# A change to a kernel

A Trainium2 kernel in Tile. Each change is traced through the code before it is run; then its result is given, and at the end why.

## The inputs

From the reference program:

~~~python
D_MODEL = 1024
BATCH = 1
SEQ = 256
DEPTH = 2
CHUNK = 64
HEAD_DIM = 64
QBLOCK = 128
ROPE_THETA = 10000.0
EPS = 1e-6
NEG = -1e30
A_HEADS = 8
IDX_HEADS = 4
IDX_DIM = 64
IDX_TOPK_MAX = 256
B_HEADS = 8
B_PAST_CHUNKS = 8
B_REL_CLIP = 256
C_HEADS = 8
D_HEADS = 8
D_KV_HEADS = 2
D_GROUP = D_HEADS // D_KV_HEADS
D_WINDOW = 128
D_WINDOW_CHUNKS = -(-D_WINDOW // CHUNK)
D_FF = 2816
CONV_WIDTH = 3
N_EVEN = (DEPTH + 1) // 2
N_ODD = DEPTH // 2
EVEN_SPLITS = (A_HEADS * HEAD_DIM, A_HEADS * HEAD_DIM, A_HEADS * HEAD_DIM,
               IDX_HEADS * IDX_DIM, IDX_DIM, IDX_HEADS,
               B_HEADS * HEAD_DIM, B_HEADS * HEAD_DIM, B_HEADS * HEAD_DIM)
ODD_SPLITS = (C_HEADS * HEAD_DIM, C_HEADS * HEAD_DIM, C_HEADS * HEAD_DIM, C_HEADS,
              D_HEADS * HEAD_DIM, D_KV_HEADS * HEAD_DIM, D_KV_HEADS * HEAD_DIM)
EVEN_IN = sum(EVEN_SPLITS)
ODD_IN = sum(ODD_SPLITS)
EVEN_OUT = (A_HEADS + B_HEADS) * HEAD_DIM
DEPTH_2 = 1
CONV_CH = D_MODEL
CONV_K = 31
def setup_inputs(seed=0):
    out = dict(first_inputs(seed))
    for name, value in second_inputs(seed + 1).items():
        if name != "x":
            out[name + "_2"] = value
    return out
def setup_inputs(seed=0):
    import zlib
    import numpy as np
    out = dict(_drawn_inputs(seed))
    spreads = {}
    factors = {'sinks': 8.0,
     'conv_dw_b_2': 8.0,
     'conv_ln_g_2': 3.172,
     'conv_ln_b_2': 26.839,
     'delta_norm_g_2': 3.784,
     'g_pl_2': 23.722,
     'g_pl_proj_2': 9.739,
     'g_ffn_2': 2.715}
    for name, (base, spread) in spreads.items():
        noise = np.random.default_rng([zlib.crc32(name.encode()), seed]).standard_normal(out[name].shape)
        drawn = base * np.exp(spread * noise) if base else spread * noise
        out[name] = jnp.asarray(drawn.astype(out[name].dtype))
    for name, factor in factors.items():
        out[name] = (out[name] * factor).astype(out[name].dtype)
    return out
~~~

## The kernel

This version passes the check below. Parts that the changes do not touch are left out, as marked.

~~~python
from contextlib import ExitStack
import numpy as np
import concourse.bacc as _bacc
import concourse.bass as bass
import concourse.tile as tile
from concourse import mybir
from concourse._compat import with_exitstack
from concourse.bass_utils import run_bass_kernel_spmd
F32 = mybir.dt.float32
FR = mybir.dt.float32r
BF = mybir.dt.bfloat16
I32 = mybir.dt.int32
AF = mybir.ActivationFunctionType
OP = mybir.AluOpType
AX = mybir.AxisListType
PSUM = bass.MemoryType.PSUM
T = 256
D = 1024
DFF = 2816
NEG = -1e30
EPS = 1e-6
LN_EPS = 1e-5
GLU_AT = {0: (0,), 1: (1,), 2: (2,), 3: (3,)}
CONV_PE = {2: (0,), 3: (1,)}
NATIVE = ("q0", "k0", "v0", "b0", "a0", "v1", "v2", "v3")
XF, XE, XO, XL = 1, 0, 0, 1
def up_down(up, down):
    s = []
    for i in range(11):
        s += [(up, 0, 8, 256 * i, 256), (up, 0, 8, DFF + 256 * i, 256)]
    for i in range(4):
        s += [(down, k0, nk, 256 * i, 256) for k0, nk in ((0, 8), (8, 7), (15, 7))]
    return s
# ... lines 34 to 57 left out
def columns():
    off, o = {}, 0
    for n, w in (("g_mix0", 8), ("g_mix1", 8), ("g_ffn0", 8), ("g_ffn1", 8), ("g_out", 8), ("g_mix2", 8),
                 ("g_ffn2", 8), ("g_pl", 8), ("cw0", 132), ("cw1", 132), ("cb0", 44), ("cb1", 44),
                 ("dw", 248), ("dwb", 8), ("lng", 8), ("lnb", 8), ("qkvw", 120), ("dng", 1),
                 ("klg", 64), ("klb", 64), ("fb", 8), ("sink", 8), ("alog", 16), ("dtb", 16)):
        off[n] = (o, w)
        o += w
    return off, o
# ... lines 67 to 93 left out
        same = p[:, None] // (2 * b) == p[None, :] // (2 * b)
        low = same & ((p[:, None] // b) % 2 == 1) & ((p[None, :] // b) % 2 == 0)
        f = np.eye(128) - low
        g = np.eye(128) - low.T
        lev.append(np.concatenate([f, g], 1))
    c["lev"] = np.concatenate(lev, 1)
    return c
CONST_A = ("ident", "cos", "sin", "mcaus", "le", "ge", "lt", "gt", "mf", "mb")
NGAIN = 64
def const_layout():
    c = constants()
    off, o = {}, 0
    for n in CONST_A:
        off[n] = (o, c[n].shape[1])
        o += c[n].shape[1]
    return c, off, o
F16 = mybir.dt.float16
WSZ = 8 * 256
class Weights:
    def __init__(self, nc, flat, spec, raw, hi, lo):
        self.nc, self.flat, self.spec = nc, flat, spec
        self.rawp, self.hip, self.lop = raw, hi, lo
        self.i, self.off = 0, 0
        self.extra, self.turn = None, 0
    def more(self, pool, n):
        self.extra, self.turn = (pool, n), 0
    def rings(self):
        if self.extra is None:
            return self.hip, self.lop, {}
        self.turn += 1
        p, n = self.extra
        if (self.turn - 1) % (n + 2) < 2:
            return self.hip, self.lop, {}
        return p, p, {"bufs": n}
    def raw(self, name):
        n, k0, nk, c0, w = self.spec[self.i]
        assert n == name, (n, name)
        t = self.rawp.tile([128, WSZ], F32, tag="raw", name=f"raw{self.i}")
        self.nc.sync.dma_start(t[:, :nk * w], bass.AP(tensor=self.flat.tensor, offset=self.flat.offset + self.off,
                                                      ap=[[nk * w, 128], [1, nk * w]]))
        self.i += 1
        self.off += 128 * nk * w
        return t[:, :nk * w].rearrange("p (k c) -> p k c", k=nk)
    def split(self, name, parts=1):
        r = self.raw(name)
        nk, w = r.shape[1], r.shape[2]
        hp, lp, kw = self.rings()
        hi = hp.tile([128, WSZ], FR, tag="hi", name=f"hi{self.i}", **kw)[:, :nk * w]
        lo = lp.tile([128, WSZ], FR, tag="lo", name=f"lo{self.i}", **kw)[:, :nk * w]
        hi, lo = (t.rearrange("p (k c) -> p k c", k=nk) for t in (hi, lo))
        n = -(-nk // parts)
        for a in range(0, nk, n):
            b = min(nk, a + n)
            self.nc.scalar.copy(hi[:, a:b], r[:, a:b])
            self.nc.vector.tensor_tensor(lo[:, a:b], r[:, a:b], hi[:, a:b].bitcast(F32), OP.subtract)
        return hi, lo
@with_exitstack
def emit(ctx, tc, A):
    nc = tc.nc
    V, S, PE = nc.vector, nc.scalar, nc.tensor
    pool = lambda name, bufs, **k: ctx.enter_context(tc.tile_pool(name=name, bufs=bufs, **k))
    cp, sp = pool("cp", 1), pool("sp", 1)
    W = Weights(nc, A["wts"], weight_spec(), pool("raw", 2), pool("hi", 2), pool("lo", 2))
    banks = {}
    def phase(stack, name, tags):
        p = stack.enter_context(tc.tile_pool(name=name, bufs=1, space=PSUM))
        banks.clear()
        banks.update({t: (p, t, n) for t, n in tags.items()})
    def bank(tag, name):
        p, tag, n = banks[tag]
        return p.tile([128, 512], F32, tag=tag, name=name, bufs=n)
    poff, npar = columns()
    gain = cp.tile([128, NGAIN], F32, name="gain")
    nc.sync.dma_start(gain, A["gain"])
    h = cp.tile([128, 8, T], F32, name="h")
    for k in range(0, 8, 2):
        nc.sync.dma_start(h[:, k:k + 2], A["xT"][:, k:k + 2])
    hg = cp.tile([128, 8, T], F32, name="hg")
    xp = pool("xp", 1)
    new_xs = lambda: xp.tile([128, 8, 512], FR, tag="xs0", name="xs0")
    xs1 = cp.tile([128, 8, 512], FR, name="xs1")
    acc = cp.tile([128, T], F32, name="acc")
    ones = cp.tile([128, 128], F32, name="ones")
    V.memset(ones, 1.0)
    onesm = cp.tile([128, 128], F32, name="onesm")
    V.memset(onesm, 1.0 / D)
    _, coff, ncst = const_layout()
    cst = cp.tile([128, ncst], F32, name="cst")
    par = cp.tile([128, npar - NGAIN], F32, name="par")
    C = {n: cst[:, o:o + w] for n, (o, w) in coff.items()}
    Pm = {n: gain[:, o:o + w] if o < NGAIN else par[:, o - NGAIN:o - NGAIN + w] for n, (o, w) in poff.items()}
    ident = C["ident"]
    def mm(out, lhsT, rhs, start=True, stop=True):
        PE.matmul(out, lhsT=lhsT, rhs=rhs, start=start, stop=stop, skip_group_check=True)
    def transpose(out, in_):
        PE.transpose(out, in_, ident)
    def mmA(out, w, xs, m, k0=0, start=True, stop=True, ks=None):
        hi, lo = w
        ks = range(hi.shape[1]) if ks is None else ks
        for n, k in enumerate(ks):
            a, b, x = hi[:, k, 128 * m:128 * m + 128], lo[:, k, 128 * m:128 * m + 128], xs[:, k0 + k]
            mm(out, a, x[:, :T], start and n == 0, False)
            mm(out, a, x[:, T:], False, False)
            mm(out, b, x[:, :T], False, stop and n == len(ks) - 1)
    def mmN(out, raw, x, m):
        n = raw.shape[1]
        for k in range(n):
            mm(out, raw[:, k, 128 * m:128 * m + 128], x[:, k], k == 0, k == n - 1)
    def mmB(out, w, xs, j, c0=0, cn=None):
        hi, lo = w
        nk, cn = hi.shape[1], cn or hi.shape[2]
        for k in range(nk):
            xh, xl = xs[:, k, 128 * j:128 * j + 128], xs[:, k, T + 128 * j:T + 128 * j + 128]
            mm(out, xh, hi[:, k, c0:c0 + cn], k == 0, False)
            mm(out, xh, lo[:, k, c0:c0 + cn], False, False)
            mm(out, xl, hi[:, k, c0:c0 + cn], False, k == nk - 1)
    def split_into(xs_k, src, scale=None):
        if scale is None:
            S.copy(xs_k[:, :T], src)
            V.tensor_tensor(xs_k[:, T:], src, xs_k[:, :T].bitcast(F32), OP.subtract)
        else:
            S.activation(xs_k[:, :T], src, AF.Copy, scale=scale)
            V.scalar_tensor_tensor(xs_k[:, T:], src, scale, xs_k[:, :T].bitcast(F32), OP.mult, OP.subtract)
    def small(n, name, bufs=2):
        return sp.tile([128, n], F32, tag=name, name=name, bufs=bufs)
    def rsqrt(out, m, n):
        t, mh = small(32, "nw_t")[:, :n], small(32, "nw_m")[:, :n]
        V.tensor_scalar(t.bitcast(I32), m.bitcast(I32), 1, None, OP.logical_shift_right)
        V.tensor_scalar(out.bitcast(I32), t.bitcast(I32), -1, 0x5F3759DF, OP.mult, OP.add)
        V.tensor_scalar(mh, m, -0.5, None, OP.mult)
        for _ in range(3):
            V.tensor_tensor(t, out, out, OP.mult)
            V.tensor_tensor(t, t, mh, OP.mult)
            V.scalar_tensor_tensor(out, t, 1.5, out, OP.add, OP.mult)
    def square_acc(k, src, dst, **scale):
        q = dst if k == 0 else sp.tile([128, T], F32, tag="sq", name="sq", bufs=2)
        S.activation(q, src, AF.Square, **scale)
        if k:
            V.tensor_tensor(dst, dst, q, OP.add)
    def mean_cols(a):
        ps = bank("t", "mc")
        for j in range(2):
            mm(ps[:, j:j + 1], a[:, 128 * j:128 * j + 128], onesm[:, 0:1])
        return ps[:, :2]
    def row_bcast(col, name):
        dg = sp.tile([128, T], F32, tag="diag", name="diag", bufs=1)
        for j in range(2):
            V.tensor_scalar(dg[:, 128 * j:128 * j + 128], ident, col[:, j:j + 1], None, OP.mult)
        ps = bank("t", name)
        mm(ps[:, :T], ones, dg)
        return ps[:, :T]
    def rstd_cols(a, eps=EPS):
        m, r = small(2, "rm"), small(2, "rs", 3)
        V.tensor_scalar(m, mean_cols(a), eps, None, OP.add)
        rsqrt(r, m, 2)
        return r
    def rstd_row(r):
        t = sp.tile([128, T], F32, tag="rsb", name="rsb", bufs=2)
        S.copy(t, row_bcast(r, "rb"))
        return t
    def residual(k, ps):
        V.tensor_tensor(h[:, k], h[:, k], ps, OP.add)
        square_acc(k, h[:, k], acc)
    def scaled_xs(rb, keep=False):
        for k in range(8):
            t = hg[:, k] if keep else sp.tile([128, T], F32, tag="xh", name="xh", bufs=2)
            V.tensor_tensor(t, hg[:, k], rb, OP.mult)
            split_into(xs1[:, k], t)
    def pieces_A(name, xs, n, use, parts=1):
        for i in range(n):
            w = W.split(name, parts)
            ps = bank("mm", "mmA")
            for m in range(2):
                mmA(ps[:, T * m:T * m + T], w, xs, m)
            for m in range(2):
                use(2 * i + m, ps[:, T * m:T * m + T])
    def ffn(up, dn, g, conv, r):
        with ExitStack() as st:
            fp = st.enter_context(tc.tile_pool(name=up, bufs=1))
            if XF:
                W.more(fp, XF)
                st.callback(lambda: setattr(W, "extra", None))
            phase(st, up + "p", {"mm": 6, "t": 2})
            for k in range(8):
                S.activation(hg[:, k], h[:, k], AF.Copy, scale=g[:, k:k + 1])
            r = r() if callable(r) else r
            rb = rstd_row(r)
            hid = fp.tile([128, 22, 512], FR, tag="hid", name="hid")
            for i in range(11):
                src = []
                for _ in range(2):
                    ps = bank("mm", "mmU")
                    w = W.raw(up) if i == 0 else W.split(up)
                    for m in range(2):
                        if i == 0:
                            mmN(ps[:, T * m:T * m + T], w, hg, m)
                        else:
                            mmA(ps[:, T * m:T * m + T], w, xs1, m)
                    src.append(ps)
                if i == 0:
                    scaled_xs(rb)
                    for q in range(2):
                        t = fp.tile([128, 512], F32, tag="uns", name="uns", bufs=2)
                        for m in range(2):
                            V.tensor_tensor(t[:, T * m:T * m + T], src[q][:, T * m:T * m + T], rb, OP.mult)
                        src[q] = t
                if conv is not None:
                    cw, cb = conv
                    for q in range(2):
                        a = fp.tile([128, 512], F32, tag=f"cv{q}", name="cv", bufs=2)
                        for m in range(2):
                            ch = 22 * q + 2 * i + m
                            x, y = src[q][:, T * m:T * m + T], a[:, T * m:T * m + T]
                            S.activation(y, x, AF.Identity, bias=cb[:, ch:ch + 1], scale=cw[:, 3 * ch + 2:3 * ch + 3])
                            for d in (1, 2):
                                V.scalar_tensor_tensor(y[:, d:], x[:, :T - d], cw[:, 3 * ch + 2 - d:3 * ch + 3 - d],
                                                       y[:, d:], OP.mult, OP.add)
                        src[q] = a
                s = fp.tile([128, 512], F32, tag="sil", name="sil", bufs=2)
                S.activation(s, src[0], AF.Silu)
                V.tensor_tensor(s, s, src[1], OP.mult)
                s3 = s.rearrange("p (m t) -> p m t", m=2)
                hh = hid[:, 2 * i:2 * i + 2]
                S.copy(hh[:, :, :T], s3)
                V.tensor_tensor(hh[:, :, T:], s3, hh[:, :, :T].bitcast(F32), OP.subtract)
            for i in range(4):
                ps = bank("mm", "mmD")
                k0 = 0
                for a in range(3):
                    w = W.split(dn)
                    for m in range(2):
                        mmA(ps[:, T * m:T * m + T], w, hid, m, k0, a == 0 and m == 0, a == 2)
                    k0 += w[0].shape[1]
                for m in range(2):
                    residual(2 * i + m, ps[:, T * m:T * m + T])
    QB = ((0, 128), (128, 384))
    def attend(hd, qT, kT, v, logits, ap, y, sink):
        ps = bank("s", "at_s")
        mm(ps[:, 0:128], qT[:, 0:128], kT[:, 0:128])
        mm(ps[:, 128:384], qT[:, 128:256], kT)
        L = logits(hd, ps)
        nm = small(2, "at_nm", 3)
        for j, (a, b) in enumerate(QB):
            V.tensor_reduce(nm[:, j:j + 1], L[:, a:b], AX.X, OP.max, negate=True)
        if sink is not None:
            V.tensor_scalar(nm, nm, sink[1][:, hd:hd + 1], None, OP.min)
        pr = ap.tile([128, 384], F32, tag="at_p", name="at_p", bufs=3)
        sm = small(2, "at_sm", 3)
        for j, (a, b) in enumerate(QB):
            S.activation(pr[:, a:b], L[:, a:b], AF.Exp, bias=nm[:, j:j + 1], accum_out=sm[:, j:j + 1])
        if sink is not None:
            es = small(2, "at_es", 3)
            S.activation(es, nm, AF.Exp, bias=sink[0][:, hd:hd + 1])
            V.tensor_tensor(sm, sm, es, OP.add)
        V.reciprocal(sm, sm)
        for j, (a, b) in enumerate(QB):
            V.tensor_scalar(pr[:, a:b], pr[:, a:b], sm[:, j:j + 1], None, OP.mult)
        tp = bank("tr", "at_t")
        for b in range(3):
            transpose(tp[:, 128 * b:128 * b + 128], pr[:, 128 * b:128 * b + 128])
        pT = ap.tile([128, 384], F32, tag="at_pT", name="at_pT", bufs=3)
        S.copy(pT, tp[:, :384])
        mm(y, v(0), pT[:, 0:256], True, False)
        mm(y[:, 128:256], v(1), pT[:, 256:384], False, True)
    def attention(qT, kT, vN, logits, ap, ys, k0, kv=lambda hd: hd, sink=None):
        for p in range(4):
            yp = bank("y", "at_y")
            for hd in (2 * p, 2 * p + 1):
                o, c = 64 * (hd % 2), kv(hd)
                attend(hd, qT[o:o + 64, p], kT(hd, o), lambda kb: vN[:, kb, 64 * c:64 * c + 64], logits, ap,
                       yp[o:o + 64, :T], sink)
            split_into(ys[:, k0 + p], yp[:, :T])
    def out_proj(name, ys, first):
        ac = [bank("mm", "mmO") for _ in range(4)]
        dst = lambda m: ac[m // 2][:, T * (m % 2):T * (m % 2) + T]
        for c in range(2):
            w = W.split(name)
            for k in range(4):
                for m in range(4):
                    mmA(dst(4 * c + m), w, ys, m, first, k == 0 and m % 2 == 0, False, ks=[k])
        w = [W.split(name) for _ in range(2)]
        for k in range(2):
            for m in range(8):
                mmA(dst(m), w[m // 4], ys, m % 4, 4 - first, False, False, ks=[k])
        for m in range(8):
            mmA(dst(m), w[m // 4], ys, m % 4, 4 - first, False, True, ks=[2, 3])
            if m % 2:
                residual(m - 1, dst(m - 1))
                residual(m, dst(m))
    def rope(dst, src, nh, ap):
        n = nh * 64
        s4 = src.rearrange("p j (n e i) -> p j n e i", e=2, i=32)
        cs = C["cos"].rearrange("p (j i) -> p j i", j=2)
        sn = C["sin"].rearrange("p (j e i) -> p j e i", j=2, e=2)
        b = ap.tile([128, 2, 512], F32, tag="rope", name="rope", bufs=1)[:, :, :n]
        b4 = b.rearrange("p j (n e i) -> p j n e i", e=2, i=32)
        for j in range(2):
            for e in range(2):
                V.tensor_tensor(b4[:, j, :, e], s4[:, j, :, 1 - e], sn[:, j, e][:, None, :].to_broadcast([128, nh, 32]),
                                OP.mult)
            V.tensor_tensor(dst[:, j].rearrange("p (n i) -> p n i", i=64), src[:, j].rearrange("p (n i) -> p n i", i=64),
                            cs[:, j][:, None, :].to_broadcast([128, nh, 64]), OP.mult)
            V.tensor_tensor(dst[:, j], dst[:, j], b[:, j], OP.add)
    def to_feat(dst, src, n):
        for a in range(0, n, 2):
            ps = bank("s", "tf")
            w = min(2, n - a)
            for b in range(w):
                for j in range(2):
                    transpose(ps[:, T * b + 128 * j:T * b + 128 * j + 128], src[:, j, 128 * (a + b):128 * (a + b) + 128])
            S.copy(dst[:, a:a + w], ps[:, :T * w].rearrange("p (a t) -> p a t", a=w))
    def nat(name, xs, *parts):
        w = W.split(name)
        for j in range(2):
            ps = bank("mm", "mmB")
            mmB(ps[:, :w[0].shape[2]], w, xs, j)
            for d, dc, a, n, rr in parts:
                S.activation(d[:, j, dc:dc + n], ps[:, a:a + n], AF.Copy, scale=rr[:, j:j + 1])
    def mask_logits(m, ap):
        def f(hd, ps):
            t = ap.tile([128, 384], F32, tag="at_l", name="at_l", bufs=3)
            V.tensor_tensor(t, ps[:, :384], m, OP.add)
            return t
        return f
    def log1pexp(dst, x, n):
        e, d, q = small(n, "lp_e", 1), small(n, "lp_d", 1), small(n, "lp_q", 1)
        V.tensor_scalar(e, x, -1.0, None, OP.mult)
        V.tensor_tensor(e, e, x, OP.min)
        S.activation(e, e, AF.Exp)
        V.tensor_scalar(d, e, 2.0, None, OP.add)
        V.reciprocal(d, d)
        V.tensor_tensor(e, e, d, OP.mult)
        V.tensor_tensor(d, e, e, OP.mult)
        V.tensor_scalar(q, d, 2.0 / 17, 2.0 / 15, OP.mult, OP.add)
        for c in (13, 11, 9, 7, 5, 3, 1):
            V.tensor_tensor(q, q, d, OP.mult)
            V.tensor_scalar(q, q, 2.0 / c, None, OP.add)
        V.tensor_tensor(dst, q, e, OP.mult)
    ATT = {"mm": 4, "s": 2, "tr": 1, "y": 1}
    def att_phase(st, name):
        phase(st, name, ATT)
        banks["t"] = banks["s"]
    with ExitStack() as st:
        ap = st.enter_context(tc.tile_pool(name="ev", bufs=1))
        if XE:
            W.more(ap, XE)
            st.callback(lambda: setattr(W, "extra", None))
        att_phase(st, "evp")
        xs0 = new_xs()
        raw = W.raw("even_in")
        nc.sync.dma_start(cst, A["cst"])
        pk = [bank("mm", "mmK") for _ in range(2)]
        for k in range(8):
            V.tensor_scalar(hg[:, k], h[:, k], Pm["g_mix0"][:, k:k + 1], None, OP.mult)
            split_into(xs0[:, k], hg[:, k])
            square_acc(k, h[:, k], acc)
        for k in range(8):
            for j in range(2):
                mm(pk[j][:, :68], hg[:, k, 128 * j:128 * j + 128], raw[:, k], k == 0, k == 7)
        r = rstd_cols(acc)
        r8 = small(2, "r8")
        V.tensor_scalar(r8, r, 0.125, None, OP.mult)
        rb, rb8 = rstd_row(r), ap.tile([128, T], F32, name="rb8")
        V.tensor_scalar(rb8, rb, 0.125, None, OP.mult)
        ki = ap.tile([128, 2, 128], F32, name="ki")
        wi = ap.tile([128, 2, 4], F32, name="wi")
        for j in range(2):
            S.activation(ki[:, j, :64], pk[j][:, :64], AF.Copy, scale=r[:, j:j + 1])
            S.activation(wi[:, j], pk[j][:, 64:68], AF.Copy, scale=r[:, j:j + 1])
        qin = ap.tile([128, 2, 512], F32, tag="nat", name="qin", bufs=2)[:, :, :256]
        nat("even_in", xs0, (qin, 0, 0, 256, r))
        nc.sync.dma_start(par, A["par"])
        mu, var = small(2, "lnmu"), small(2, "lnv")
        V.tensor_reduce(mu, ki[:, :, :64], AX.X, OP.add)
        V.tensor_scalar(mu, mu, 1.0 / 64, None, OP.mult)
        kc = ap.tile([128, 2, 128], F32, name="kc")
        for j in range(2):
            V.tensor_scalar(kc[:, j, :64], ki[:, j, :64], mu[:, j:j + 1], None, OP.subtract)
            S.activation(kc[:, j, 64:], kc[:, j, :64], AF.Square, accum_out=var[:, j:j + 1])
        V.tensor_scalar(var, var, 1.0 / 64, EPS, OP.mult, OP.add)
        rk = small(2, "lnr")
        rsqrt(rk, var, 2)
        for j in range(2):
            V.scalar_tensor_tensor(ki[:, j, :64], kc[:, j, :64], rk[:, j:j + 1], Pm["klg"], OP.mult, OP.mult)
            V.tensor_tensor(ki[:, j, :64], ki[:, j, :64], Pm["klb"], OP.add)
        kir = ap.tile([128, 2, 128], F32, name="kir")
        rope(kir[:, :, :64], ki[:, :, :64], 1, ap)
        V.tensor_copy(kir[:, :, 64:], kir[:, :, :64])
        qir = ap.tile([128, 2, 256], F32, name="qir")
        rope(qir, qin, 4, ap)
        qiT = ap.tile([128, 2, T], F32, name="qiT")
        kiT = ap.tile([128, 1, T], F32, name="kiT")
        to_feat(kiT, kir, 1)
        to_feat(qiT, qir, 2)
        sc = ap.tile([128, 384], F32, name="sc")
        nc.sync.dma_start(sc, A["mchunk"])
        so = ap.tile([128, 384], F32, name="so")
        for hd in range(4):
            o, p = 64 * (hd % 2), hd // 2
            ps = bank("s", "ix")
            mm(ps[:, 0:128], qiT[o:o + 64, p, 0:128], kiT[o:o + 64, 0, 0:128])
            mm(ps[:, 128:384], qiT[o:o + 64, p, 128:256], kiT[o:o + 64, 0])
            rl = ap.tile([128, 384], F32, tag="rl", name="rl", bufs=2)
            S.activation(rl, ps[:, :384], AF.Relu)
            for j, (a, b) in enumerate(QB):
                if hd == 0:
                    V.tensor_scalar(so[:, a:b], rl[:, a:b], wi[:, j, hd:hd + 1], None, OP.mult)
                else:
                    V.scalar_tensor_tensor(so[:, a:b], rl[:, a:b], wi[:, j, hd:hd + 1], so[:, a:b], OP.mult, OP.add)
        V.tensor_tensor(sc, sc, so, OP.add)
        mx = ap.tile([128, 2, 8], F32, name="mx8")
# ... lines 505 to 508 left out
        bias = ap.tile([128, 384], F32, name="bias")
        V.tensor_scalar(bias, sc, -2e38, NEG, OP.is_gt, OP.mult)
        qa = ap.tile([128, 2, 512], F32, tag="nat", name="qa", bufs=2)
        ka = ap.tile([128, 2, 512], F32, tag="nat", name="ka", bufs=2)
        qr = ap.tile([128, 2, 512], F32, tag="roped", name="qr")
        kr = ap.tile([128, 2, 512], F32, tag="roped", name="kr")
        qaT = ap.tile([128, 4, T], F32, name="qaT")
        kaT = ap.tile([128, 4, T], F32, name="kaT")
        va = ap.tile([128, 2, 512], F32, name="va")
# ... lines 518 to 528 left out
        qbT = ap.tile([128, 4, T], F32, name="qbT")
        kbT = ap.tile([128, 4, T], F32, name="kbT")
        vb = ap.tile([128, 2, 512], F32, name="vb")
# ... lines 532 to 535 left out
        def rel_logits(hd, ps):
            t = ap.tile([128, 384], F32, tag="at_l", name="at_l", bufs=3)
            rb_ = ap.tile([128, 384], F32, tag="relb", name="relb", bufs=3)
            nc.sync.dma_start(rb_, A["relb"][:, hd])
            V.tensor_tensor(t, ps[:, :384], rb_, OP.add)
            return t
# ... lines 542 to 544 left out
    with ExitStack() as st:
        ap = st.enter_context(tc.tile_pool(name="od", bufs=1))
# ... lines 547 to 551 left out
        raw = W.raw("odd_in")
# ... lines 553 to 562 left out
        fc = ap.tile([128, 2, 8], F32, name="fc")
        qd = ap.tile([128, 2, 512], F32, name="qd")
        kd = ap.tile([128, 2, 128], F32, name="kd")
        vd = ap.tile([128, 2, 128], F32, name="vd")
# ... lines 567 to 569 left out
        rb, rb8 = rstd_row(r), ap.tile([128, T], F32, name="rb8")
# ... lines 571 to 573 left out
        qr = ap.tile([128, 2, 512], F32, name="qr")
        kr = ap.tile([128, 2, 128], F32, name="kr")
        kr2 = ap.tile([128, 2, 256], F32, name="kr2")
        qdT = ap.tile([128, 4, T], F32, name="qdT")
        kdT = ap.tile([128, 2, T], F32, name="kdT")
# ... lines 579 to 586 left out
        mwin = ap.tile([128, 384], F32, name="mwin")
# ... lines 588 to 590 left out
        fx = ap.tile([128, 16], F32, name="fx")
        V.tensor_tensor(fx.rearrange("p (j n) -> p j n", j=2), fc,
                        Pm["fb"][:, None, :].to_broadcast([128, 2, 8]), OP.add)
        lf = ap.tile([128, 16], F32, name="lf")
# ... lines 595 to 601 left out
        fq = ap.tile([128, 16], F32, name="fq")
        V.tensor_copy(fq, ps[:, :16])
        leo = ap.tile([128, T], F32, name="leo")
        V.tensor_copy(leo[:, :128], C["le"])
        V.tensor_copy(leo[:, 128:], ones)
        fk = ap.tile([128, 8, 384], F32, name="fk")
# ... lines 608 to 614 left out
        qcT = ap.tile([128, 4, T], F32, name="qcT")
        kcT = ap.tile([128, 4, T], F32, name="kcT")
        vc = ap.tile([128, 2, 512], F32, name="vc")
# ... lines 618 to 621 left out
        def forget_logits(hd, ps):
            t = ap.tile([128, 384], F32, tag="at_l", name="at_l", bufs=3)
            for j, (a, b) in enumerate(QB):
                V.scalar_tensor_tensor(t[:, a:b], ps[:, a:b], fq[:, 8 * j + hd:8 * j + hd + 1], fk[:, hd, a:b],
                                       OP.add, OP.add)
            return t
# ... lines 628 to 630 left out
    with ExitStack() as st:
        dp = st.enter_context(tc.tile_pool(name="dp", bufs=1))
        phase(st, "dpp", {"mm": 3, "t": 1, "d0": 2, "d1": 2})
        lev = dp.tile([128, 7, 256], F16, name="lev")
# ... lines 635 to 637 left out
        acc2 = dp.tile([128, T], F32, name="acc2")
# ... lines 639 to 648 left out
        raw = W.raw("in2")
        ab = dp.tile([128, 2, 32], F32, name="ab")
# ... lines 651 to 658 left out
        beta = dp.tile([128, 2, 16], F32, name="beta")
# ... lines 660 to 662 left out
        gx, gl = dp.tile([128, 32], F32, name="gx"), dp.tile([128, 32], F32, name="gl")
# ... lines 664 to 678 left out
        gneg, gsuf = dp.tile([128, 32], F32, name="gneg"), dp.tile([128, 32], F32, name="gsuf")
        V.tensor_scalar(gneg, ps[:, 0:32], -1.0, None, OP.mult)
        V.tensor_copy(gsuf, ps[:, 32:64])
        mbf = dp.tile([128, 3, 128], BF, name="mbf")
        for i, n in enumerate(("ident", "mf", "mb")):
            V.tensor_copy(mbf[:, i], C[n])
        id16 = dp.tile([128, 128], F16, name="id16")
# ... lines 686 to 688 left out
        qT = dp.tile([128, 8, T], F32, name="qT")
        kT = dp.tile([128, 8, T], F32, name="kT")
        vN = dp.tile([128, 8, T], F32, name="vN")
        oT, zs = qT, kT
        cv = dp.tile([128, 8, T], F32, name="cv")
        one1 = ones[:, 0:1]
        qe, ke = dp.tile([128, 16], F32, name="qe"), dp.tile([128, 16], F32, name="ke")
        oss = dp.tile([128, 16], F32, name="oss")
        kn, kr2_ = dp.tile([128, 16], F32, name="kn"), dp.tile([128, 16], F32, name="kr2_")
        bk = dp.tile([128, 2, 16], F32, name="bk")
# ... lines 699 to 701 left out
        dl = dls.enter_context(tc.tile_pool(name="dl", bufs=1))
        def decay(hd):
            e = dl.tile([128, 768], F32, tag=f"E{hd % 2}", name="E", bufs=2)
            for d in range(2):
                tri = C["le"] if d == 0 else C["ge"]
                col = [16 * j + 8 * d + hd for j in range(2)]
                row = [gl[:, c:c + 1].to_broadcast([128, 128]) for c in col]
                ps = bank("t", "ge")
                blocks = ((0, 1, gsuf), (0, 0, gneg), (1, 1, gneg)) if d == 0 else \
                    ((0, 0, gneg), (1, 1, gneg), (1, 0, gsuf))
                for b, (s, c, bias) in enumerate(blocks):
# ... lines 713 to 720 left out
        def proj(key):
            native = key in NATIVE
            w = W.raw("in2") if native else W.split("in2", 2)
            ps = bank("mm", "mmA")
            for m in range(2):
                if native:
                    mmN(ps[:, T * m:T * m + T], w, hg, m)
                else:
                    mmA(ps[:, T * m:T * m + T], w, xs1, m)
            return ps
        def qkv_piece(i, t, fin):
# ... lines 732 to 735 left out
            for m in range(2):
# ... lines 737 to 739 left out
                if first:
                    u = dp.tile([128, T], F32, tag="qu", name="qu", bufs=1)
                    V.tensor_tensor(u, x, rb12, OP.mult)
                    x = u
                y = dp.tile([128, T], F32, tag="qy", name="qy", bufs=2)
# ... lines 745 to 750 left out
        def sums(dst, i, to):
            ps = []
            def f(m, y):
                S.activation(dst[:, 2 * i + m], y, AF.Silu)
                q = sp.tile([128, T], F32, tag="sq", name="sq", bufs=2)
                S.activation(q, dst[:, 2 * i + m], AF.Square)
                if m == 0:
                    ps.append(bank("t", "ss"))
                for j in range(2):
                    mm(ps[0][:, 2 * j + m:2 * j + m + 1], q[:, 128 * j:128 * j + 128], one1)
                if m == 1:
                    V.tensor_copy(to[:, 4 * i:4 * i + 4], ps[0][:, :4])
            return f
        def value(i):
            def f(m, y):
                v = dp.tile([128, T], F32, tag="vt", name="vt", bufs=2)
                S.activation(v, y, AF.Silu)
                ps = bank("t", "vtr")
                for j in range(2):
                    transpose(ps[:, 128 * j:128 * j + 128], v[:, 128 * j:128 * j + 128])
                for j in range(2):
                    c = 4 * i + 2 * j + m
                    S.activation(vN[:, 2 * i + m, 128 * j:128 * j + 128], ps[:, 128 * j:128 * j + 128], AF.Copy,
                                 scale=kn[:, c:c + 1])
            return f
        def norms(i):
            s = slice(4 * i, 4 * i + 4)
            V.tensor_scalar(qe[:, s], qe[:, s], EPS, EPS * 128, OP.add, OP.mult)
            V.tensor_scalar(ke[:, s], ke[:, s], EPS, None, OP.add)
            rsqrt(kn[:, s], ke[:, s], 4)
            V.tensor_tensor(kr2_[:, s], kn[:, s], kn[:, s], OP.mult)
            V.tensor_tensor(kn[:, s], kn[:, s], ke[:, s], OP.mult)
            for j in range(2):
                k2 = kr2_[:, 4 * i + 2 * j:4 * i + 2 * j + 2]
                V.tensor_tensor(bk[:, j].rearrange("p (d n) -> p d n", d=2)[:, :, 2 * i:2 * i + 2],
                                beta[:, j].rearrange("p (d n) -> p d n", d=2)[:, :, 2 * i:2 * i + 2],
                                k2[:, None, :].to_broadcast([128, 2, 2]), OP.mult)
        def r4(t):
            return t.rearrange("p (d a b) -> p d a b", d=2, a=2)
        def lv(L):
            return lev[:, L].rearrange("p (d b) -> p d b", d=2)[:, :, None, :].to_broadcast([128, 2, 2, 128])
        b4 = [slice(128 * i, 128 * i + 128) for i in range(4)]
        def delta(hd, e):
# ... lines 794 to 798 left out
            U = dl.tile([128, 768], F32, tag=f"U{m}", name="U", bufs=1)
            for ps, dst in ((kk, U), (qk, e)):
                for d in range(2):
                    cut = 256 if d == 0 else 128
                    for a, b, j in ((0, cut, 0), (cut, 384, 1)):
                        V.scalar_tensor_tensor(dst[:, 384 * d + a:384 * d + b], ps[:, 128 * d + a:128 * d + b],
# ... lines 805 to 808 left out
            u16 = dl.tile([128, 512], F16, tag=f"u16{m}", name="u16", bufs=1)
            S.copy(u16, Ud)
            X = XT = None
            for L in range(7):
                ps = bank(f"d{m}", "ivp")
                for b in b4:
                    mm(ps[:, b], u16[:, b], id16 if X is None else X[:, b])
                Z = dl.tile([128, 512], F16, tag=f"Z{m}", name="Z", bufs=2)
                V.tensor_tensor(r4(Z), r4(ps), lv(L), OP.mult)
                if L == 0:
                    X = Z
                elif L < 6:
# ... lines 821 to 823 left out
                    X = dl.tile([128, 512], F16, tag=f"X{m}", name="X", bufs=2)
                    S.copy(X, px)
                py = bank(f"d{m}", "ivy")
                for b in b4:
                    mm(py[:, b], Z[:, b], id16 if XT is None else XT[:, b])
                XT = dl.tile([128, 512], BF if L == 6 else F16, tag=f"XT{m}", name="XT", bufs=2)
                S.copy(XT, py)
            vh = vN[:, hd]
            ws = dl.tile([128, 512], F32, tag=f"ws{m}", name="ws", bufs=1)
            def solve(dst, rhs, blk):
                r16 = dl.tile([128, T], BF, tag=f"r16{m}", name="r16", bufs=1)
                S.copy(r16, rhs)
                for it in range(3):
# ... lines 837 to 839 left out
                    if it == 0:
                        S.copy(dst, ps[:, :T])
                    else:
                        V.tensor_tensor(dst, dst, ps[:, :T], OP.add)
                    if it == 2:
# ... lines 845 to 848 left out
                    r16 = dl.tile([128, T], BF, tag=f"r16{m}", name="r16", bufs=1)
# ... lines 850 to 854 left out
            rf = dl.tile([128, T], F32, tag=f"rf{m}", name="rf", bufs=1)
# ... lines 856 to 862 left out
            q = sp.tile([128, T], F32, tag="sq", name="sq", bufs=2)
# ... lines 864 to 869 left out
        cpad = xp.tile([128, 8, T + 30], F32, tag="xs0", name="cpad")
        V.memset(cpad[:, :, 0:15], 0.0)
        V.memset(cpad[:, :, T + 15:], 0.0)
        def glu(i):
            pb = proj(f"b{i}")
            sg = dp.tile([128, 512], F32, tag="sg", name="sg", bufs=1)
            S.activation(sg, pb, AF.Tanh, scale=0.5)
            pa = proj(f"a{i}")
            V.scalar_tensor_tensor(cpad[:, 2 * i:2 * i + 2, 15:15 + T], sg.rearrange("p (m t) -> p m t", m=2), 1.0,
                                   pa.rearrange("p (m t) -> p m t", m=2), OP.add, OP.mult)
        def conv31(k):
            cw = dwh[:, 31 * k:31 * k + 31]
            S.activation(cv[:, k], cpad[:, k, 15:15 + T], AF.Identity, scale=cw[:, 15:16], bias=Pm["dwb"][:, k:k + 1])
            for t in range(31):
                if t != 15:
                    V.scalar_tensor_tensor(cv[:, k], cpad[:, k, t:t + T], cw[:, t:t + 1], cv[:, k], OP.mult, OP.add)
        def conv31_pe(k):
            cw = dwh[:, 31 * k:31 * k + 31]
            wh = dp.tile([128, 31], FR, tag="cwh", name="cwh")
            wl = dp.tile([128, 31], F32, tag="cwl", name="cwl")
            S.copy(wh, cw)
            V.tensor_tensor(wl, cw, wh.bitcast(F32), OP.subtract)
            cs = dp.tile([128, 2, T + 30], FR, tag="ccs", name="ccs")
# ... lines 893 to 895 left out
            for t in range(31):
                dg = dp.tile([128, 2, 128], FR, tag="cdg", name="cdg", bufs=2)
# ... lines 898 to 901 left out
                mm(ps[:, :T], dg[:, 1], cs[:, 0, t:t + T], False, t == 30)
            S.activation(cv[:, k], ps[:, :T], AF.Identity, bias=Pm["dwb"][:, k:k + 1])
        for i in range(4):
            E = [decay(2 * i + m) for m in range(2)]
# ... lines 906 to 919 left out
        def act_z(m, ps):
            S.activation(zs[:, m], ps, AF.Silu)
        pieces_A("in2", xs1, 4, act_z, 2)
        tg = hg
        def act_g(m, ps):
            S.activation(tg[:, m], ps, AF.Tanh, scale=0.5)
        pieces_A("in2", xs1, 4, act_g, 2)
        tb = vN
        def act_b(m, ps):
            S.activation(tb[:, m], ps, AF.Tanh, scale=0.5)
# ... lines 930 to 934 left out
        for k in range(8):
            mm(ps[:, :T], onesm, cv[:, k], k == 0, k == 7)
        mu = sp.tile([128, T], F32, tag="xh2", name="mu", bufs=2)
        S.copy(mu, ps[:, :T])
        for k in range(8):
            V.tensor_tensor(cv[:, k], cv[:, k], mu, OP.subtract)
            square_acc(k, cv[:, k], acc2)
        lrb = rstd_row(rstd_cols(acc2, LN_EPS))
        ycs = new_xs()
        for k in range(8):
            t = sp.tile([128, T], F32, tag="xh", name="xh", bufs=2)
            V.scalar_tensor_tensor(t, cv[:, k], Pm["lng"][:, k:k + 1], lrb, OP.mult, OP.mult)
            t2 = sp.tile([128, T], F32, tag="xh2", name="xh2", bufs=2)
            S.activation(t2, t, AF.Silu, bias=Pm["lnb"][:, k:k + 1])
            split_into(ycs[:, k], t2)
        def gate_conv(m, ps):
            V.scalar_tensor_tensor(tg[:, m], tg[:, m], 1.0, ps, OP.add, OP.mult)
        pieces_A("conv_out", ycs, 4, gate_conv, 2)
        om = dp.tile([128, 16], F32, name="om")
        V.scalar_tensor_tensor(om, oss, 1.0 / 128, qe, OP.mult, OP.add)
        oms = dp.tile([128, 16], F32, name="oms")
# ... lines 956 to 958 left out
        yds = st.enter_context(tc.tile_pool(name="dq", bufs=1)).tile([128, 8, 512], FR, name="yds")
        for hd in range(8):
            c = 4 * (hd // 2) + hd % 2
            rp = row_bcast(oms[:, c:c + 3:2], "orb")
            t = sp.tile([128, T], F32, tag="xh", name="xh", bufs=2)
            V.scalar_tensor_tensor(t, oT[:, hd], Pm["dng"][:, 0:1], zs[:, hd], OP.mult, OP.mult)
            t2 = sp.tile([128, T], F32, tag="xh2", name="xh2", bufs=2)
# ... lines 966 to 979 left out
    with ExitStack() as st:
        dp = st.enter_context(tc.tile_pool(name="fin", bufs=1))
# ... lines 982 to 985 left out
        gpl, gfin = dp.tile([128, D], F32, name="gpl"), dp.tile([128, D], F32, name="gfin")
        pT = dp.tile([128, 2, T], F32, name="pT")
# ... lines 988 to 996 left out
        pxs = dp.tile([128, 2, 512], FR, name="pxs")
# ... lines 998 to 1000 left out
        pl = dp.tile([128, 2, D], F32, name="pl")
        for j in range(2):
            sq2 = small(2, "plsq")
            for c in range(2):
# ... lines 1005 to 1007 left out
                junk = dp.tile([128, 512], F32, tag="junk", name="junk", bufs=2)
# ... lines 1009 to 1015 left out
        xo = dp.tile([128, 2, D], F32, name="xo")
        fs = [small(4, f"fs{j}", 1) for j in range(2)]
        for i in range(4):
            w = W.split("pl_gate")
            for j in range(2):
# ... lines 1021 to 1023 left out
                t = dp.tile([128, 256], F32, tag="fsg", name="fsg", bufs=2)
# ... lines 1025 to 1030 left out
                junk = dp.tile([128, 512], F32, tag="junk", name="junk", bufs=2)
# ... lines 1032 to 1080 left out
def kernel(x, norm_mix_g, norm_ffn_g, norm_out_g, even_w_in, even_w_out, idx_k_ln_g, idx_k_ln_b, rel_bias, odd_w_in,
# ... lines 1082 to 1087 left out
    A = {n: nc.dram_tensor(f"in_{n}_dram", a.shape, mybir.dt.from_np(a.dtype), kind="ExternalInput").ap()
         for n, a in ins.items()}
    A["out"] = nc.dram_tensor("out_0_dram", (T, D), F32, kind="ExternalOutput").ap()
# ... lines 1091 to 1095 left out
~~~

## The check

Each version is built for the chip and then run in the instruction-level simulator with its race detector on. The run must end, and the outputs must be finite and agree with the reference within bounds. A version can fail by a data race, a semaphore race, a deadlock, NaN or inf, wrong values, a read of memory that it has not written, or a refusal by the build. The simulator fills memory that was never written with NaN and refuses most reads of bytes that still belong to an earlier tile. Tile gives a tile its slot at its first write; tiles of one tag take their slots in the order in which the code first writes them, while other ready work may be reordered; a deadlock over slots is found when the kernel is built. The race detector takes semaphore waits and drains, with what follows from them, as order. Queue order serves between TensorE's matmuls and transposes, except in the row-tile case below; on another engine it does not order a compute instruction's write after an earlier compute instruction's read, whatever the distance. It also counts as data races, when nothing orders them, two engines on one PSUM bank and 32-partition quadrant, reads included; two matmuls from different row tiles of one tiling mode into one bank and quadrant; and two Pool instructions in which different Q7 cores both read or both write the same 16 partitions, the cores being counted from each operand's start partition. A wait on an engine's compute instruction covers its earlier compute instructions. Most reads of SBUF or PSUM bytes last written under another tensor's name are refused, padding included.

## Change 1, to the kernel above

~~~diff
--- before.py
+++ after.py
@@ -293,7 +293,7 @@
                 if i == 0:
                     scaled_xs(rb)
                     for q in range(2):
-                        t = fp.tile([128, 512], F32, tag="uns", name="uns", bufs=2)
+                        t = fp.tile([128, 512], F32, tag="sil", name="uns", bufs=2)
                         for m in range(2):
                             V.tensor_tensor(t[:, T * m:T * m + T], src[q][:, T * m:T * m + T], rb, OP.mult)
                         src[q] = t
~~~

### Trace

1. The single hunk, in `ffn`, changes the tag of the two `uns` tiles from `"uns"` to `"sil"`. The shape [128, 512] F32 and `bufs=2` are unchanged. Tag `uns` (2 slots of 2048 bytes per partition) disappears from pool `fp`, and tag `sil` (2 slots) now serves the two `uns` tiles of i = 0 and the `s` tile of every i from 0 to 10. No PSUM bank, index or dtype changes.

2. Order of first writes in tag `sil` at i = 0. `for q in range(2): t = fp.tile(... tag="sil", name="uns", bufs=2)` writes uns0 (slot 0), then uns1 (slot 1), each by two `V.tensor_tensor(t[...], src[q][...], rb, OP.mult)`. Later `s = fp.tile([128, 512], F32, tag="sil", name="sil", bufs=2)` is first written by `S.activation(s, src[0], AF.Silu)`. That third tile needs the slot of uns0 or uns1 released.

3. Question: does the release of a slot depend on s itself? The answer hangs on `conv`. With `conv is not None`, the block reads `x = src[q][...]` (uns_q) in `S.activation(y, x, AF.Identity, ...)` and in the `V.scalar_tensor_tensor(y[:, d:], x[:, :T - d], ...)` pairs, then does `src[q] = a`. So uns0 is last read by the taps of q = 0 and uns1 by those of q = 1, all before s in code. The Silu then reads `cv0`, and `V.tensor_tensor(s, s, src[1], OP.mult)` reads `cv1`. Slot 0 frees after the q = 0 taps; s can enter it. No cycle there.

4. With `conv` None, src[0] stays uns0 and src[1] stays uns1. `S.activation(s, src[0], AF.Silu)` reads uns0 while being the first write of s, and `V.tensor_tensor(s, s, src[1], OP.mult)` reads uns1 after s is written. Tags hold two slots: uns0 is released only after the Silu, which needs a slot for its output; uns1 is released only after the multiply, which reads s. Both releases wait for s, and s waits for a release. That would be a closed cycle over slots, found at build.

5. Question: is any call made with conv None? The calls to `ffn(up, dn, g, conv, r)` are not among the printed lines. The printed evidence is indirect. `columns()` lists `("cw0", 132), ("cw1", 132), ("cb0", 44), ("cb1", 44)`: 44 channels blocks times 3 taps, for two layers, matching `cw[:, 3 * ch + 2 ...]` and `cb[:, ch]` with ch up to 43. The gains, however, are `g_ffn0`, `g_ffn1` and `g_ffn2`: three feed-forward blocks. No `cw2` or `cb2` exists.

6. The third is the second model's feed-forward; `DEPTH_2 = 1`, and the input factors name `g_ffn_2`. `conv` can be None only because the code tests `if conv is not None:`, and with conv parameters for 0 and 1 only, the call for `g_ffn2` passes None. That call runs the same i = 0 path: `w = W.raw(up) if i == 0` and the `uns` loop are unconditional on conv. So step 4 applies to it.

7. Test for an escape in that third call. `bufs=2` on both tiles gives exactly two slots; no third. The pool `fp` is entered anew per call, so no earlier slot adds room. `src[q] = t` rebinds src to the tiles, so the Silu input is truly uns0 and not the PSUM bank. Aliasing s onto uns0 in place would need the same tile, yet s is a distinct tile. The release of a tile depends on all its accessors, and the Silu is an accessor of uns0. The cycle stands.

8. Remaining places. For i ≥ 1 src holds PSUM banks or conv tiles, and s alternates two slots: s of i is read by `S.copy(hh[:, :, :T], s3)` and the subtract, then freed. Space shrinks by 4096 bytes per partition in `fp`, so no refusal for room. Operand dtypes and engines are as before; the Silu still runs on ScalarE with SBUF or PSUM input.

9. Weighing: the conv feed-forwards get through, with s waiting on the taps of uns0. The feed-forward of `g_ffn2`, without conv parameters, needs three live tiles of a two-slot tag, on every schedule. The call itself is unprinted, which leaves a little doubt. The forecast is a deadlock over slots, found when the kernel is built.

Verdict before the run: it deadlocks (chance of passing: 5 in 100).

### Result

The version deadlocked.

~~~text
DeadlockException: Deadlock detected!
Tile sil_13112 (needed by I-13113, InstActivation from kernel.py::313) is waiting for a slot of tag 'sil' (without tag= or offset=, a tile's tag is its name) of pool 'up2' (bufs=2); all of that tag's slots are held by uns_13106, uns_13109.
Tile mmU_13462 (needed by I-13469, InstMatmult from kernel.py::187) is waiting for a slot of tag 'mm' of pool 'up2p' (bufs=6); all of that tag's slots are held by mmU_13117, mmU_13172, mmU_13232, mmU_13287, mmU_13347, mmU_13402.
Tile hi157_13635 (needed by I-13637, InstTensorCopy from kernel.py::147) is waiting for a slot of tag 'hi' of pool 'hi' (bufs=2); all of that tag's slots are held by hi154_13465, hi155_13520.
Tile raw158_13748 (needed by I-13749, InstDMACopy from kernel.py::132) is waiting for a slot of tag 'raw' of pool 'raw' (bufs=2); all of that tag's slots are held by raw156_13633, raw157_13693.
If the tiles on a line above must be live at the same time, raise bufs= for their tag or give some of them another tag.
  line 1091, in kernel: with tile.TileContext(nc) as tc:
~~~

## Trying a fix

Step 4 found this fault, and step 6 the call. In pool 'up2', `sil_13112`, first written by activation I-13113, waits on tag 'sil' with bufs=2, held by `uns_13106` and `uns_13109`. Three tiles live together need three slots, set at both printed `fp.tile` calls of the tag.

~~~diff
--- before.py
+++ after.py
@@ -294,5 +294,5 @@
                     scaled_xs(rb)
                     for q in range(2):
-                        t = fp.tile([128, 512], F32, tag="sil", name="uns", bufs=2)
+                        t = fp.tile([128, 512], F32, tag="sil", name="uns", bufs=3)
                         for m in range(2):
                             V.tensor_tensor(t[:, T * m:T * m + T], src[q][:, T * m:T * m + T], rb, OP.mult)
@@ -310,5 +310,5 @@
                                                        y[:, d:], OP.mult, OP.add)
                         src[q] = a
-                s = fp.tile([128, 512], F32, tag="sil", name="sil", bufs=2)
+                s = fp.tile([128, 512], F32, tag="sil", name="sil", bufs=3)
                 S.activation(s, src[0], AF.Silu)
                 V.tensor_tensor(s, s, src[1], OP.mult)
~~~

The first `s` takes the third slot, so the Silu and the multiply can run and release both `uns` tiles; the next `s` takes a released slot. The shared tag needs 6144 bytes per partition, against 8192 for the two original tags, so room is no new risk. The waits for 'mm', 'hi' and 'raw' slots follow from the stalled Silu. A different placement in the pool leaves little doubt. Chance of passing: 96 in 100.

The patched version passed the check.

The pass confirms that three slots of `sil` are enough in all the `ffn` calls; it does not show that both `bufs=3` edits are needed, and the patched version was not run on a chip. The patch cures the fault and adds no order. It gives up 2048 of the 4096 bytes per partition that the change saved. At i = 0 with `conv` None, the Silu could instead write in place into `src[0]`, with `s` naming that tile, keeping two slots; this was not run. For i ≥ 1 with `conv` None, `src[0]` and `src[1]` are PSUM banks, so `s` must stay a tile in SBUF: by the Trainium skill's page on PSUM, a VectorE instruction may take at most one tensor input from there.

## Why change 1 failed

The rule is that tiles which must be live together need enough slots, or another tag; the message says so itself. Under Tile a slot frees only after the last use of its tile, and for at least one of the tag's slots that use may not depend on the tile that waits. Before the change, tag `uns` held its two tiles and `sil` was free for `s`, so no release waited on the tile that needed it.

On a chip. The build stops while the instructions are being ordered, so no program exists and nothing reaches a chip.

The trace in hindsight. The forecast was right, and by the real cause. Steps 2 and 4 decided it, and they hold. Steps 5 and 6 rested on left-out lines: the calls to `ffn` are not printed, and that the third one passes None was inferred from `g_ffn2` having no `cw2` or `cb2`. The pool name and the two held tiles in the message bear that inference out. Step 3's claim that the feed-forwards with conv get through on two slots agrees with the message, which lists no tile of an earlier feed-forward; the patched version gives them three slots and so does not test it. The sizes recount: 2048 bytes per tile, 4096 saved, channel index up to 43. No second fault showed.

To carry over. When a tile's tag is merged with another, count the tiles of the shared tag that are live at the first write of the next one, on every branch, including an optional stage such as `conv is None` whose absence lengthens a tile's life into the instruction that needs the slot.
